# A change to a kernel

A Trainium2 kernel in Tile for eight cores. Each change is traced through the code before it is run; then its result is given, and at the end why.

## The reference

~~~python
import jax, jax.numpy as jnp
from jax import lax
import numpy as np
D_MODEL = 1024
BATCH = 1
SEQ = 512
DEPTH = 2
CHUNK = 64
SC_WIDTH = D_MODEL // 2
SC_KERNEL = 3
GLA_HEADS = 4
GLA_DK = D_MODEL // 2 // GLA_HEADS
GLA_DV = D_MODEL // GLA_HEADS
GLA_RANK = 16
GLA_GATE_NORM = 16.0
CF_KERNEL = 31
MLP_HIDDEN = 4 * D_MODEL
EPS = 1e-6
GLA_KEY = GLA_HEADS * GLA_DK
GLA_VAL = GLA_HEADS * GLA_DV
AB_SPLIT = (SC_WIDTH, SC_WIDTH, SC_WIDTH, GLA_KEY, GLA_KEY, GLA_VAL, GLA_VAL, GLA_RANK)
AB_IN = sum(AB_SPLIT)
AB_MIX = SC_WIDTH + GLA_VAL
kernel_name = "hybrid_shortconv_gla_conformer_trunk"
def rms_norm(x, g):
    xf = x.astype(jnp.float32)
    y = xf * lax.rsqrt(jnp.mean(jnp.square(xf), axis=-1, keepdims=True) + EPS)
    return (y * g.astype(jnp.float32)).astype(x.dtype)
def layer_norm(x, g, b):
    xf = x.astype(jnp.float32)
    mu = jnp.mean(xf, axis=-1, keepdims=True)
    xc = xf - mu
    y = xc * lax.rsqrt(jnp.mean(jnp.square(xc), axis=-1, keepdims=True) + EPS)
    return (y * g.astype(jnp.float32) + b.astype(jnp.float32)).astype(x.dtype)
def causal_depthwise_conv(x, w):
    K, C = w.shape
    return lax.conv_general_dilated(
        x, w[:, None, :].astype(x.dtype), window_strides=(1,), padding=[(K - 1, 0)],
        dimension_numbers=('NWC', 'WIO', 'NWC'), feature_group_count=C)
def split_cols(z, sizes):
    idx, acc = [], 0
    for s in sizes[:-1]:
        acc += s
        idx.append(acc)
    return jnp.split(z, idx, axis=-1)
def gla_chunked(q, k, v, gk, g_out, norm_g):
    B, T, _ = q.shape
    N = T // CHUNK
    out_dtype = v.dtype
    def heads(t, d):
        return t.reshape(B, N, CHUNK, GLA_HEADS, d).transpose(1, 0, 3, 2, 4).astype(jnp.float32)
    qh = heads(q, GLA_DK) * (GLA_DK ** -0.5)
    kh = heads(k, GLA_DK)
    vh = heads(v, GLA_DV)
    gh = heads(jax.nn.log_sigmoid(gk.astype(jnp.float32)) / GLA_GATE_NORM, GLA_DK)
    causal = jnp.tril(jnp.ones((CHUNK, CHUNK), dtype=bool))[None, None, :, :, None]
    def body(S, inp):
        qc, kc, vc, gc = inp
        b = jnp.cumsum(gc, axis=2)
        b_last = b[:, :, -1, :]
        o_inter = jnp.einsum('bhik,bhkv->bhiv', qc * jnp.exp(b), S)
        diff = b[:, :, :, None, :] - b[:, :, None, :, :]
        decay = jnp.where(causal, jnp.exp(jnp.minimum(diff, 0.0)), 0.0)
        attn = jnp.einsum('bhik,bhijk,bhjk->bhij', qc, decay, kc)
        o = o_inter + jnp.einsum('bhij,bhjv->bhiv', attn, vc)
        S_new = S * jnp.exp(b_last)[..., None] + jnp.einsum(
            'bhjk,bhjv->bhkv', kc * jnp.exp(b_last[:, :, None, :] - b), vc)
        return S_new, o
    S0 = jnp.zeros((B, GLA_HEADS, GLA_DK, GLA_DV), jnp.float32)
    _, o = lax.scan(body, S0, (qh, kh, vh, gh))
    o = o.transpose(1, 0, 3, 2, 4).reshape(B, T, GLA_HEADS, GLA_DV)
    o = rms_norm(o, norm_g) * jax.nn.silu(g_out.astype(jnp.float32).reshape(B, T, GLA_HEADS, GLA_DV))
    return o.reshape(B, T, GLA_VAL).astype(out_dtype)
def shortconv_gla_mixer(h, w_in, w_gk2, b_gk2, w_sc, gla_norm_g, w_out):
    z = h @ w_in
    sc_x, sc_b, sc_c, q, k, v, g_out, gk_lr = split_cols(z, AB_SPLIT)
    y_a = sc_b * causal_depthwise_conv(sc_c * sc_x, w_sc)
    gk = gk_lr @ w_gk2 + b_gk2
    y_b = gla_chunked(q, k, v, gk, g_out, gla_norm_g)
    return jnp.concatenate([y_a, y_b], axis=-1) @ w_out
def conformer_conv(h, w_pw1, b_pw1, w_dw, b_dw, ln_g, ln_b, w_pw2, b_pw2):
    u = h @ w_pw1 + b_pw1
    u1, u2 = jnp.split(u, 2, axis=-1)
    u = u1 * jax.nn.sigmoid(u2)
    d = causal_depthwise_conv(u, w_dw) + b_dw
    d = jax.nn.silu(layer_norm(d, ln_g, ln_b))
    return d @ w_pw2 + b_pw2
def setup_float32(seed: int = 0) -> dict:
    key = jax.random.key(0)
    ks = iter(jax.random.split(key, 32))
    ne = (DEPTH + 1) // 2
    no = DEPTH // 2
    D = D_MODEL
    def nrm(shape, scale):
        return jax.random.normal(next(ks), shape, jnp.float32) * scale
    def gain(shape):
        return 1.0 + nrm(shape, 0.02)
    return {
        "x": nrm((BATCH, SEQ, D), 1.0),
        "norm_mix_pre": gain((DEPTH, D)),
        "norm_mix_post": gain((DEPTH, D)),
        "norm_mlp_pre": gain((DEPTH, D)),
        "norm_mlp_post": gain((DEPTH, D)),
        "ab_w_in": nrm((ne, D, AB_IN), D ** -0.5),
        "gla_w_gk2": nrm((ne, GLA_RANK, GLA_KEY), GLA_RANK ** -0.5),
        "gla_b_gk2": nrm((ne, GLA_KEY), 0.01),
        "sc_w_conv": nrm((ne, SC_KERNEL, SC_WIDTH), SC_KERNEL ** -0.5),
        "gla_norm_g": gain((ne, GLA_DV)),
        "ab_w_out": nrm((ne, AB_MIX, D), AB_MIX ** -0.5),
        "cf_w_pw1": nrm((no, D, 2 * D), D ** -0.5),
        "cf_b_pw1": nrm((no, 2 * D), 0.01),
        "cf_w_dw": nrm((no, CF_KERNEL, D), CF_KERNEL ** -0.5),
        "cf_b_dw": nrm((no, D), 0.01),
        "cf_ln_g": gain((no, D)),
        "cf_ln_b": nrm((no, D), 0.01),
        "cf_w_pw2": nrm((no, D, D), D ** -0.5),
        "cf_b_pw2": nrm((no, D), 0.01),
        "mlp_w1": nrm((DEPTH, D, MLP_HIDDEN), D ** -0.5),
        "mlp_w2": nrm((DEPTH, MLP_HIDDEN, D), MLP_HIDDEN ** -0.5),
    }
def reference_float32(x, norm_mix_pre, norm_mix_post, norm_mlp_pre, norm_mlp_post,
              ab_w_in, gla_w_gk2, gla_b_gk2, sc_w_conv, gla_norm_g, ab_w_out,
              cf_w_pw1, cf_b_pw1, cf_w_dw, cf_b_dw, cf_ln_g, cf_ln_b, cf_w_pw2, cf_b_pw2,
              mlp_w1, mlp_w2):
    for layer in range(DEPTH):
        i = layer // 2
        h = rms_norm(x, norm_mix_pre[layer])
        if layer % 2 == 0:
            y = shortconv_gla_mixer(h, ab_w_in[i], gla_w_gk2[i], gla_b_gk2[i],
                                    sc_w_conv[i], gla_norm_g[i], ab_w_out[i])
        else:
            y = conformer_conv(h, cf_w_pw1[i], cf_b_pw1[i], cf_w_dw[i], cf_b_dw[i],
                               cf_ln_g[i], cf_ln_b[i], cf_w_pw2[i], cf_b_pw2[i])
        x = x + rms_norm(y, norm_mix_post[layer])
        h = rms_norm(x, norm_mlp_pre[layer])
        y = jnp.square(jax.nn.relu(h @ mlp_w1[layer])) @ mlp_w2[layer]
        x = x + rms_norm(y, norm_mlp_post[layer])
    return x
_drawn_inputs = setup_float32
def setup_float32(seed=0):
    import zlib
    import numpy as np
    out = dict(_drawn_inputs(seed))
    spreads = {}
    factors = {'norm_mix_post': 2.914,
     'norm_mlp_pre': 3.347,
     'norm_mlp_post': 10.866,
     'gla_b_gk2': 8.0,
     'gla_norm_g': 5.177,
     'cf_b_pw1': 8.0,
     'cf_b_dw': 5.486,
     'cf_ln_g': 24.762,
     'cf_ln_b': 49.831,
     'cf_b_pw2': 35.471}
    for name, (base, spread) in spreads.items():
        noise = np.random.default_rng([zlib.crc32(name.encode()), seed]).standard_normal(out[name].shape)
        drawn = base * np.exp(spread * noise) if base else spread * noise
        out[name] = __import__('jax').numpy.asarray(drawn.astype(out[name].dtype))
    for name, factor in factors.items():
        out[name] = (out[name] * factor).astype(out[name].dtype)
    return out
def setup_inputs():
    return {k: jnp.asarray(v).astype(jnp.bfloat16) for k, v in setup_float32(0).items()}
def reference(**inputs):
    out = reference_float32(**{k: v.astype(jnp.float32) for k, v in inputs.items()})
    return jax.tree.map(lambda v: v.astype(jnp.bfloat16), out)
~~~

## The kernel

This version passes the check below.

~~~python
import numpy as np
import concourse.tile as tile
import concourse.bass as bass
from concourse import mybir
BF = mybir.dt.bfloat16
F32 = mybir.dt.float32
A = mybir.ActivationFunctionType
Op = mybir.AluOpType
ALL = [list(range(8))]
EPS = 1e-6
def input_shard_spec():
    m = ("core_a", "core_b", "hbm")
    return {
        "mlp_w1": (None, None, m),
        "mlp_w2": (None, m, None),
        "cf_w_dw": (None, None, m),
        "cf_b_dw": (None, m),
    }
def kernel(tc, ins, outs):
    nc = tc.nc
    class Pinned:
        def __init__(self, eng):
            self.eng = eng
        def __getattr__(self, nm):
            f = getattr(self.eng, nm)
            def call(*a, **k):
                return tc.keep_in_program_order(f(*a, **k))
            return call
    V, S, P, T = Pinned(nc.vector), Pinned(nc.scalar), Pinned(nc.gpsimd), Pinned(nc.tensor)
    out = outs[0]
    pid = nc.sync.partition_id()
    half = pid // 4
    j = pid % 4
    ahalf = nc.scalar.partition_id() // 4
    vpid = nc.vector.partition_id()
    vj = vpid % 4
    flags_np = np.zeros((8, 128, 2), np.float32)
    flags_np[4:, :, 0] = 1.0
    flags_d = nc.inline_tensor(flags_np)
    ident_d = nc.inline_tensor(np.eye(128, dtype=np.float32))
    tri_np = np.zeros((128, 64), np.float32)
    for p in range(128):
        tri_np[p, (p % 64):] = 1.0
    tri_d = nc.inline_tensor(tri_np)
    import contextlib
    with contextlib.ExitStack() as st:
        sb = st.enter_context(tc.sbuf_pool(name="sb", bufs=1))
        pm = st.enter_context(tc.psum_pool(name="pm", bufs=4))
        px = st.enter_context(tc.psum_pool(name="px", bufs=2))
        py = st.enter_context(tc.psum_pool(name="py", bufs=1))
        alias = {"hf0_1": "hf0_0", "hf0_2": "hf0_0", "hf1_1": "hf1_0", "hf1_2": "hf1_0", "oall0": "w_p2", "oall1": "w1_0", "xc": "of", "sig": "sg", "hn": "u", "xt": "rsrc0", "junk2": "rsrc1", "onesf": "rdst0"}
        def tl(name, shape, dt=BF):
            return sb.tile(shape, dt, name=alias.get(name, name))
        def mm_bank(name="mm"):
            return pm.tile([128, 512], F32, name="mm")
        S.preload_act_table_set("natural_log_exp_and_others")
        L = nc.sync
        G = nc.gpsimd
        xt = tl("xt", [128, 2, 1024])
        L.dma_start(out=xt[:, 0], in_=ins["x"][0, bass.ds(half * 256, 128), :])
        S.dma_start(out=xt[:, 1], in_=ins["x"][0, bass.ds(ahalf * 256 + 128, 128), :])
        identf = tl("identf", [128, 128], F32)
        G.dma_start(out=identf[:], in_=ident_d[:])
        vrA = tl("vrA", [16, 128])
        G.memset(vrA[:], 0.0)
        G.dma_start(out=vrA[0:8, :], in_=ins["norm_mix_pre"][0:1, :].rearrange("l (c p) -> (l c) p", p=128))
        xh = tl("xh", [2, 1024])
        L.dma_start(out=xh[:], in_=ins["x"][0, 254:256, :])
        w_in = ins["ab_w_in"][0]
        def wcols(name, off, n, mul):
            t = tl(name, [128, 8, n])
            L.dma_start(out=t[:], in_=w_in[:, bass.ds(j * mul + off, n)].rearrange("(k p) c -> p k c", p=128))
            return t
        w_lr = tl("w_lr", [128, 8, 16])
        L.dma_start(out=w_lr[:], in_=w_in[:, 4608:4624].rearrange("(k p) c -> p k c", p=128))
        wgk2 = tl("wgk2", [16, 128])
        L.dma_start(out=wgk2[:], in_=ins["gla_w_gk2"][0, :, bass.ds(j * 128, 128)])
        L.dma_start(out=vrA[8:9, :], in_=ins["gla_b_gk2"][0:1, bass.ds(j * 128, 128)])
        w_k = wcols("w_k", 2048, 128, 128)
        w_v = wcols("w_v", 2560, 256, 256)
        w_q = wcols("w_q", 1536, 128, 128)
        vr = tl("vr", [128, 128])
        flags = tl("flags", [128, 2], F32)
        L.dma_start(out=flags[:], in_=flags_d[bass.ds(pid, 1)].rearrange("a p f -> (a p) f"))
        L.dma_start(out=vr[91:94, :], in_=ins["sc_w_conv"][0, :, bass.ds(j * 128, 128)])
        L.dma_start(out=vr[94:95, :], in_=ins["cf_b_pw1"][0:1, bass.ds(pid * 128, 128)])
        L.dma_start(out=vr[95:96, :], in_=ins["cf_b_pw1"][0:1, bass.ds(pid * 128 + 1024, 128)])
        w_g = wcols("w_g", 3584, 256, 256)
        w_sx = wcols("w_sx", 0, 128, 128)
        w_sc = wcols("w_sc", 1024, 128, 128)
        w_sb = wcols("w_sb", 512, 128, 128)
        tri = tl("tri", [128, 64], F32)
        G.dma_start(out=tri[:], in_=tri_d[:])
        for nm, r0 in (("norm_mix_pre", 0), ("norm_mix_post", 16), ("norm_mlp_pre", 32), ("norm_mlp_post", 48)):
            G.dma_start(out=vr[r0:r0 + 16, :], in_=ins[nm][:, :].rearrange("l (c p) -> (l c) p", p=128))
        for nm, r0, r in (("cf_ln_g", 64, 8), ("cf_ln_b", 72, 8), ("cf_b_pw2", 80, 8), ("gla_norm_g", 88, 2), ("gla_b_gk2", 90, 1)):
            src = ins[nm][:, 0:128 * r]
            G.dma_start(out=vr[r0:r0 + r, :], in_=src.rearrange("l (c p) -> (l c) p", p=128))
        G.dma_start(out=vr[96:97, :], in_=ins["cf_b_dw"][:, :])
        G.dma_start(out=vr[97:128, :], in_=ins["cf_w_dw"][0])
        bp2 = tl("bp2", [1, 1024])
        G.dma_start(out=bp2[:], in_=ins["cf_b_pw2"][:, :])
        w_o = tl("w_o", [128, 3, 1024])
        L.dma_start(out=w_o[:, 0], in_=ins["ab_w_out"][0, bass.ds(j * 128, 128), :])
        L.dma_start(out=w_o[:, 1:3], in_=ins["ab_w_out"][0, bass.ds(j * 256 + 512, 256), :].rearrange("(k p) c -> p k c", p=128))
        xr = tl("xr", [64, 1024])
        for h in range(2):
            L.dma_start(out=xr[h * 32:h * 32 + 32], in_=ins["x"][0, bass.ds(pid * 32 + h * 256, 32), :])
        def gate(t, src):
            if src is not None:
                P.tensor_copy(t, src)
        w1 = [tl(f"w1_{l}", [128, 8, 512]) for l in range(2)]
        w2 = [tl(f"w2_{l}", [128, 4, 1024]) for l in range(2)]
        w_p1 = tl("w_p1", [128, 2, 8, 128])
        w_p2 = tl("w_p2", [128, 8, 1024])
        def load_w1(l, src=None):
            for k in range(0, 8, 4):
                gate(w1[l][0:1, k, 0:1], src)
                L.dma_start(out=w1[l][:, k:k + 4], in_=ins["mlp_w1"][l, k * 128:(k + 4) * 128].rearrange("(k p) c -> p k c", p=128))
        def load_w2(l, src=None):
            for k in range(0, 4, 2):
                gate(w2[l][0:1, k, 0:1], src)
                L.dma_start(out=w2[l][:, k:k + 2], in_=ins["mlp_w2"][l, k * 128:(k + 2) * 128].rearrange("(k p) c -> p k c", p=128))
        def load_p1(src):
            for h in range(2):
                gate(w_p1[0:1, h, 0, 0:1], src)
                L.dma_start(out=w_p1[:, h], in_=ins["cf_w_pw1"][0, :, bass.ds(pid * 128 + h * 1024, 128)].rearrange("(k p) c -> p k c", p=128))
        def load_p2(src):
            for k in range(0, 8, 2):
                gate(w_p2[0:1, k, 0:1], src)
                L.dma_start(out=w_p2[:, k:k + 2], in_=ins["cf_w_pw2"][0, k * 128:(k + 2) * 128].rearrange("(k p) c -> p k c", p=128))
        ident = tl("ident", [128, 128])
        onesd = tl("onesd", [128, 128])
        V.memset(onesd[:], 1.0 / 1024)
        ones256 = tl("ones256", [128, 128])
        V.memset(ones256[:], 1.0 / 256)
        ones1 = tl("ones1", [1, 64])
        V.memset(ones1[:], 1.0)
        eps = tl("eps", [128, 1], F32)
        V.memset(eps[:], EPS)
        wz = tl("wz", [128, 512])
        V.memset(wz[:], 0.0)
        onesf = tl("onesf", [128, 256], F32)
        V.memset(onesf[:], 1.0)
        Gt = tl("Gt", [128, 257], F32)
        V.memset(Gt[:, 0:1], 0.0)
        c40 = tl("c40", [128, 1], F32)
        V.memset(c40[:], 40.0)
        vsel = tl("vsel", [128, 4], F32)
        V.memset(vsel[:], 0.0)
        vdum = tl("vdum", [128, 1], F32)
        V.tensor_copy(vdum[:], vsel[:, bass.ds(vj, 1)])
        ssq = tl("ssq", [128, 3], F32)
        KK = tl("KK", [128, 4, 4, 64])
        V.memset(KK[:], 0.0)
        def warm(n, rhs=None):
            d = mm_bank()
            for _ in range(n):
                T.matmul(d[:], lhsT=onesd[:], rhs=wz[:] if rhs is None else rhs, start=True, stop=True)
        warm(9)
        at = tl("at", [128, 2, 128])
        V.memset(at[:], 0.0)
        up = tl("up", [128, 30 + 512])
        V.memset(up[:, 0:30], 0.0)
        V.tensor_copy(ident[:], identf[:])
        vec = tl("vec", [128, 128], F32)
        vecb = tl("vecb", [128, 32])
        def bc(col, n=8, w=64):
            return vec[:, col:col + n].unsqueeze(2).broadcast_to([128, n, w])
        def bca(w):
            return veca[:, 0:8].unsqueeze(2).broadcast_to([128, 8, w])
        junk = tl("junk", [128, 1024])
        junk2 = tl("junk2", [128, 1024])
        rs = tl("rs", [128, 3], F32)
        hn = tl("hn", [128, 2, 1024])
        hh = tl("hh", [2, 1024])
        hT = tl("hT", [128, 8, 258])
        S.activation(junk[:], xt[:, 0], A.Square, accum_out=ssq[:, 0:1])
        V.scalar_tensor_tensor(out=junk2[:], in0=xt[:, 1], scalar=1.0, in1=xt[:, 1], op0=Op.mult, op1=Op.mult, accum_out=ssq[:, 1:2])
        S.activation(rs[:, 0:2], ssq[:, 0:2], A.Ln, scale=1.0 / 1024, bias=eps[:])
        S.activation(rs[:, 0:2], rs[:, 0:2], A.Exp, scale=-0.5)
        S.activation(junk[0:2], xh[:], A.Square, accum_out=ssq[0:2, 2:3])
        S.activation(rs[0:2, 2:3], ssq[0:2, 2:3], A.Ln, scale=1.0 / 1024, bias=eps[0:2])
        S.activation(rs[0:2, 2:3], rs[0:2, 2:3], A.Exp, scale=-0.5)
        vpa = px.tile([128, 16], BF, name="sm")
        T.transpose(vpa[:], vrA[:], ident[0:16, 0:16])
        veca = tl("veca", [128, 16], F32)
        V.tensor_copy(veca[:], vpa[:])
        for q in range(2):
            V.tensor_scalar(out=hn[:, q], in0=xt[:, q], scalar1=rs[:, q:q + 1], scalar2=None, op0=Op.mult)
        for q in range(2):
            tp = px.tile([128, 8, 128], BF, name="sm")
            for k in range(8):
                T.transpose(tp[:, k], hn[:, q, k * 128:(k + 1) * 128], ident[:])
            warm(2)
            V.tensor_tensor(out=hT[:, 0:5, 2 + q * 128:2 + (q + 1) * 128], in0=tp[:, 0:5], in1=veca[:, 0:5].unsqueeze(2).broadcast_to([128, 5, 128]), op=Op.mult)
            for k in range(5, 8):
                S.activation(hT[:, k, 2 + q * 128:2 + (q + 1) * 128], tp[:, k], A.Copy, scale=veca[:, k:k + 1])
        hr = hT[:, :, 2:258]
        def proj(o, w, c0=0, n=128, rhs=None):
            for k in range(8):
                T.matmul(o, lhsT=w[:, k, c0:c0 + n], rhs=(hr if rhs is None else rhs)[:, k], start=(k == 0), stop=(k == 7), skip_group_check=True)
            return o
        V.tensor_scalar(out=hh[:], in0=xh[:], scalar1=rs[0:2, 2:3], scalar2=flags[0:2, 0:1], op0=Op.mult, op1=Op.mult)
        lr_ps = proj(mm_bank()[0:16, 0:256], w_lr, 0, 16)
        lrT = tl("lrT", [16, 256])
        V.tensor_copy(lrT[:], lr_ps)
        gk_ps = mm_bank()[:, 0:256]
        T.matmul(gk_ps, lhsT=wgk2[:], rhs=lrT[:], start=True, stop=True)
        t1 = tl("t1", [128, 256], F32)
        xg = tl("xg", [128, 256], F32)
        S.activation(t1[:], gk_ps, A.Abs, bias=veca[:, 8:9])
        V.tensor_scalar(out=xg[:], in0=gk_ps, scalar1=veca[:, 8:9], scalar2=-160.0, op0=Op.add, op1=Op.max)
        S.activation(t1[:], t1[:], A.Exp, scale=-1.0)
        S.activation(t1[:], t1[:], A.Ln, bias=1.0)
        k_ps = proj(mm_bank()[:, 0:256], w_k)
        v_ps = mm_bank()[:].rearrange("p (b c) -> p b c", b=2)
        for tb in range(2):
            for k in range(8):
                T.matmul(v_ps[:, tb], lhsT=hr[:, k, tb * 128:(tb + 1) * 128], rhs=w_v[:, k], start=(k == 0), stop=(k == 7), skip_group_check=True)
        tph = px.tile([128, 8, 2], BF, name="sm")
        for k in range(8):
            T.transpose(tph[:, k], hh[:, k * 128:(k + 1) * 128], ident[0:2, 0:2])
        q_ps = proj(mm_bank()[:, 0:256], w_q)
        V.scalar_tensor_tensor(out=xg[:], in0=xg[:], scalar=0.0, in1=t1[:], op0=Op.min, op1=Op.subtract)
        V.tensor_tensor_scan(out=Gt[:, 1:257], data0=onesf[:], data1=xg[:], initial=0.0, op0=Op.mult, op1=Op.add)
        Gm = Gt[:, 1:257].rearrange("p (m i) -> p m i", i=16)
        ref = Gm[:, :, 7]
        refc = ref.rearrange("p (c s) -> p c s", c=4)
        gs = Gt[:, 0:256].rearrange("p (c i) -> p c i", i=64)[:, :, 0]
        ge = Gt[:, 1:257].rearrange("p (c i) -> p c i", i=64)[:, :, 63]
        D = tl("D", [128, 256], F32)
        sm = tl("sm_", [128, 132], F32)
        V.tensor_tensor(out=D[:].rearrange("p (m i) -> p m i", i=16), in0=Gm, in1=ref.unsqueeze(2).broadcast_to([128, 16, 16]), op=Op.subtract)
        Ek = tl("Ek", [128, 256], F32)
        S.activation(Ek[:], D[:], A.Exp, scale=-1.0 / 16)
        def c44(x):
            return x.unsqueeze(2).broadcast_to([128, 4, 4])
        def s4(o):
            return sm[:, o:o + 16].rearrange("p (c s) -> p c s", c=4)
        V.tensor_tensor(out=s4(32), in0=Gt[:, 256:257].unsqueeze(2).broadcast_to([128, 4, 4]), in1=refc, op=Op.subtract)
        V.tensor_tensor(out=s4(0), in0=refc, in1=c44(gs), op=Op.subtract)
        V.tensor_tensor(out=s4(16), in0=c44(ge), in1=refc, op=Op.subtract)
        V.tensor_copy(sm[:, 48:64], ref)
        V.tensor_tensor(out=sm[:, 128:132], in0=ge, in1=gs, op=Op.subtract)
        V.tensor_tensor(out=sm[:, 64:128].rearrange("p (c s r) -> p c s r", c=4, s=4), in0=refc.unsqueeze(3).broadcast_to([128, 4, 4, 4]), in1=refc.unsqueeze(2).broadcast_to([128, 4, 4, 4]), op=Op.subtract)
        V.tensor_scalar(out=sm[:, 64:128], in0=sm[:, 64:128], scalar1=0.0, scalar2=None, op0=Op.min)
        S.activation(sm[:], sm[:], A.Exp, scale=1.0 / 16)
        vsb = tl("vsb", [128, 2, 256])
        S.copy(vsb[:], v_ps)
        Eq = tl("Eq", [128, 256], F32)
        S.activation(Eq[:], D[:], A.Exp, scale=1.0 / 16)
        er, el, elE, erX, ec = sm[:, 0:16], sm[:, 16:32], sm[:, 32:48], sm[:, 48:64], sm[:, 128:132]
        dfac = sm[:, 64:128].rearrange("p (c s r) -> p c s r", c=4, s=4)
        def sub(x):
            return x[:].rearrange("p (m i) -> p m i", i=16)
        def b16(x):
            return x.unsqueeze(2).broadcast_to([128, 16, 16])
        kk = tl("kk", [128, 256])
        V.tensor_tensor(out=kk[:], in0=k_ps, in1=Ek[:], op=Op.mult)
        g_ps = mm_bank()[:].rearrange("p (b c) -> p b c", b=2)
        proj(g_ps[:, 0], w_g, 0)
        kdE = tl("kdE", [128, 256])
        V.tensor_tensor(out=sub(kdE), in0=sub(kk), in1=b16(elE), op=Op.mult)
        kd = tl("kd", [128, 256])
        V.tensor_tensor(out=sub(kd), in0=sub(kk), in1=b16(el), op=Op.mult)
        V.tensor_tensor(out=hT[:, :, 0:2], in0=tph[:], in1=bca(2), op=Op.mult)
        kk4 = kk[:].rearrange("p (c s i) -> p c s i", c=4, s=4)
        for s in range(2):
            P.tensor_tensor(out=KK[:, s, :, 0:16 * (s + 1)].rearrange("p c (s i) -> p c s i", i=16), in0=kk4[:, :, 0:s + 1],
                            in1=dfac[:, :, s, 0:s + 1].unsqueeze(3).broadcast_to([128, 4, s + 1, 16]), op=Op.mult)
        kdp = px.tile([128, 2, 128], BF, name="sm")
        for tb in range(2):
            T.transpose(kdp[:, tb], kdE[:, tb * 128:(tb + 1) * 128], ident[:])
        kdET = tl("kdET", [128, 2, 128])
        V.tensor_copy(kdET[:], kdp[:])
        kdp = px.tile([128, 2, 128], BF, name="sm")
        for tb in range(2):
            T.transpose(kdp[:, tb], kd[:, tb * 128:(tb + 1) * 128], ident[:])
        kdT = tl("kdT", [128, 2, 128])
        s_ps = py.tile([128, 256], F32, name="acc1")
        for tb in range(2):
            T.matmul(s_ps[:], lhsT=kdET[:, tb], rhs=vsb[:, tb], start=(tb == 0), stop=(tb == 1))
        Sout = tl("Sout", [128, 256])
        V.tensor_copy(Sout[:], s_ps[:])
        V.tensor_copy(kdT[:], kdp[:])
        vps = px.tile([128, 128], BF, name="sm")
        T.transpose(vps[:], vr[:], ident[:])
        S.copy(vec[:], vps[:])
        S.copy(vecb[:], vps[:, 96:128])
        dg3 = tl("dg3", [128, 3, 128])
        for i in range(3):
            P.tensor_scalar(out=dg3[:, i], in0=ident[:], scalar1=vec[:, 91 + i:92 + i], scalar2=None, op0=Op.mult)
        Srx = tl("Srx", [128, 8, 256])
        with tc.collective(replica_groups=ALL, shared_outs=[Srx[:]], sems=1) as cc:
            inc = cc.remote_dma_broadcast_einops(Srx[:], Sout[:], remote_sem=cc.sems[0], repeat="R p f -> S p R f")
            cc.wait_inc(cc.sems[0], inc, acquire=[Srx[:]])
        xres = tl("xres", [128, 8, 64], F32)
        xb2 = tl("xb2", [128, 8, 64])
        xg2 = tl("xg2", [128, 8, 64], F32)
        sq = tl("sq", [128, 8, 64])
        sqx = tl("sqx", [128, 8, 64])
        sx2 = tl("sx2", [128, 64], F32)
        st2 = tl("st2", [128, 8, 2, 64])
        yg = tl("yg", [128, 8, 64])
        ygg = tl("ygg", [128, 8, 64], F32)
        zz = tl("zz", [128, 8, 64], F32)
        tb_ = tl("tb_", [128, 8, 64], F32)
        lg = tl("lg", [128, 64], F32)
        r1 = tl("r1", [128, 64], F32)
        r1q = tl("r1q", [128, 64], F32)
        r2 = tl("r2", [128, 64], F32)
        m1 = tl("m1", [128, 64], F32)
        m2 = tl("m2", [128, 64], F32)
        HV = (slice(0, 4), slice(4, 8))
        def bk(r, n=4):
            return r[:].unsqueeze(1).broadcast_to([128, n, 64])
        def prep(gcol):
            S.activation(sqx[:], xres[:], A.Square)
            S.mul(xb2[:], xres[:], 2.0)
            if gcol is not None:
                V.tensor_tensor(out=xg2[:], in0=xres[:], in1=bc(gcol), op=Op.mult)
        def prep_pe():
            ps = px.tile([128, 64], F32, name="sm")
            for k in range(8):
                T.matmul(ps[:], lhsT=onesd[:], rhs=sqx[:, k], start=(k == 0), stop=(k == 7))
            S.copy(sx2[:], ps[:])
        def norms(ys2, gpost, gpre, nwarm=0):
            ps1 = px.tile([128, 64], F32, name="sm")
            if gpre is not None:
                ps2 = px.tile([128, 2, 64], F32, name="sm")
            for a, b, y in ys2:
                V.tensor_tensor(out=yg[:, a:b], in0=y, in1=bc(gpost + a, b - a), op=Op.mult)
                S.activation(sq[:, a:b], y, A.Square)
                if gpre is not None:
                    V.tensor_tensor(out=st2[:, a:b, 0], in0=xb2[:, a:b], in1=yg[:, a:b], op=Op.mult)
                    V.tensor_tensor(out=st2[:, a:b, 1], in0=yg[:, a:b], in1=yg[:, a:b], op=Op.mult)
                for k in range(a, b):
                    T.matmul(ps1[:], lhsT=onesd[:], rhs=sq[:, k], start=(k == 0), stop=(k == 7))
                if gpre is not None:
                    for k in range(a, b):
                        T.matmul(ps2[:], lhsT=onesd[:], rhs=st2[:, k], start=(k == 0), stop=(k == 7))
            S.activation(lg[:], ps1[:], A.Ln, bias=eps[:])
            S.activation(r1[:], lg[:], A.Exp, scale=-0.5)
            if gpre is None:
                return
            S.activation(r1q[:], lg[:], A.Exp, scale=-1.0)
            warm(nwarm, sq[:].rearrange("p k t -> p (k t)"))
            V.tensor_tensor(out=ygg[:], in0=yg[:], in1=bc(gpre), op=Op.mult)
            for h in range(2):
                P.tensor_tensor(out=zz[:, HV[h]], in0=ygg[:, HV[h]], in1=bk(r1), op=Op.mult)
            V.tensor_tensor(out=m1[:], in0=ps2[:, 0], in1=r1[:], op=Op.mult)
            V.tensor_tensor(out=m2[:], in0=ps2[:, 1], in1=r1q[:], op=Op.mult)
            V.tensor_tensor(out=m1[:], in0=m1[:], in1=sx2[:], op=Op.add)
            V.tensor_tensor(out=m1[:], in0=m1[:], in1=m2[:], op=Op.add)
            S.activation(r2[:], m1[:], A.Ln, bias=eps[:])
            S.activation(r2[:], r2[:], A.Exp, scale=-0.5)
        proj(g_ps[:, 1], w_g, 128)
        Sb = tl("Sb", [128, 3, 256])
        u02 = mm_bank()[:].rearrange("p (b c) -> p b c", b=2)
        u1 = mm_bank()[:, 0:256]
        T.matmul(u02[:, 0], lhsT=kdT[0:64, 0], rhs=vsb[0:64, 0], start=True, stop=True, skip_group_check=True)
        T.matmul(u1, lhsT=kdT[64:128, 0], rhs=vsb[64:128, 0], start=True, stop=True, skip_group_check=True)
        T.matmul(u02[:, 1], lhsT=kdT[0:64, 1], rhs=vsb[0:64, 1], start=True, stop=True, skip_group_check=True)
        qq = tl("qq", [128, 256])
        V.scalar_tensor_tensor(out=qq[:], in0=q_ps, scalar=float(128 ** -0.5), in1=Eq[:], op0=Op.mult, op1=Op.mult)
        for s in range(2, 4):
            V.tensor_tensor(out=KK[:, s, :, 0:16 * (s + 1)].rearrange("p c (s i) -> p c s i", i=16), in0=kk4[:, :, 0:s + 1],
                            in1=dfac[:, :, s, 0:s + 1].unsqueeze(3).broadcast_to([128, 4, s + 1, 16]), op=Op.mult)
        qb = tl("qb", [128, 256])
        V.tensor_tensor(out=sub(qb), in0=sub(qq), in1=b16(er), op=Op.mult)
        qx = tl("qx", [128, 256])
        V.tensor_tensor(out=sub(qx), in0=sub(qq), in1=b16(erX), op=Op.mult)
        V.tensor_copy(Sb[:, 0], u02[:, 0])
        V.scalar_tensor_tensor(out=Sb[:, 1], in0=Sb[:, 0], scalar=ec[:, 1:2], in1=u1, op0=Op.mult, op1=Op.add)
        V.scalar_tensor_tensor(out=Sb[:, 2], in0=Sb[:, 1], scalar=ec[:, 2:3], in1=u02[:, 1], op0=Op.mult, op1=Op.add)
        sgt = tl("sgt", [128, 2, 256], F32)
        S.activation(sgt[:], g_ps, A.Relu, bias=c40[:])
        S.activation(sgt[:], sgt[:], A.Exp, scale=-1.0, bias=c40[:])
        S.activation(sgt[:], sgt[:], A.Ln, bias=1.0)
        S.activation(sgt[:], sgt[:], A.Exp, scale=-1.0)
        sx = proj(mm_bank()[:, 0:258], w_sx, rhs=hT)
        sxs = tl("sxs", [128, 258], F32)
        S.copy(sxs[:], sx)
        at_ps = px.tile([128, 2, 64], F32, name="sm")
        for c in range(4):
            pb = (c % 2) * 64
            for s in range(4):
                T.matmul(at_ps[pb:pb + 64, c // 2, s * 16:(s + 1) * 16], lhsT=KK[:, s, c], rhs=qq[:, c * 64 + s * 16:c * 64 + (s + 1) * 16], start=True, stop=True)
        for h in range(2):
            hp = slice(h * 64, h * 64 + 64)
            V.tensor_tensor(out=at[hp, :, hp], in0=at_ps[hp], in1=tri[hp].unsqueeze(1).broadcast_to([64, 2, 64]), op=Op.mult)
        sc = proj(mm_bank()[:, 0:258], w_sc, rhs=hT)
        o_ps = [py.tile([128, 256], F32, name=f"acc{b}") for b in range(2)]
        for b in range(2):
            for tb in range(2):
                T.matmul(o_ps[b][:, tb * 128:(tb + 1) * 128], lhsT=vsb[:, tb, b * 128:(b + 1) * 128], rhs=at[:, tb], start=(tb == 0), stop=False, skip_group_check=True)
                for c in (2 * tb, 2 * tb + 1):
                    if c:
                        T.matmul(o_ps[b][:, c * 64:(c + 1) * 64], lhsT=Sb[:, c - 1, b * 128:(b + 1) * 128], rhs=qb[:, c * 64:(c + 1) * 64], start=False, stop=False, skip_group_check=True)
        load_w1(0, Srx[0:1, 0, 0:1])
        load_w2(0, Srx[0:1, 0, 0:1])
        Sin = tl("Sin", [128, 256])
        V.tensor_scalar(out=Sin[:], in0=Srx[:, bass.ds(vj, 1), :].rearrange("p a f -> p (a f)"), scalar1=flags[:, 0:1], scalar2=None, op0=Op.mult)
        for b in range(2):
            T.matmul(o_ps[b][:], lhsT=Sin[:, b * 128:(b + 1) * 128], rhs=qx[:], start=False, stop=True, skip_group_check=True)
        sg = tl("sg", [128, 2, 256], F32)
        for b in range(2):
            V.scalar_tensor_tensor(out=sg[:, b], in0=g_ps[:, b], scalar=vec[:, 88 + b:89 + b], in1=sgt[:, b], op0=Op.mult, op1=Op.mult)
        osq = tl("osq", [128, 2, 256])
        of = tl("of", [128, 2, 256], F32)
        for b in range(2):
            S.activation(osq[:, b], o_ps[b][:], A.Square)
        for b in (1, 0):
            V.tensor_tensor(out=of[:, b], in0=o_ps[b][:], in1=sg[:, b], op=Op.mult)
        oms = px.tile([128, 256], F32, name="sm")
        for b in range(2):
            T.matmul(oms[:], lhsT=ones256[:], rhs=osq[:, b], start=(b == 0), stop=(b == 1))
        cx = tl("cx", [128, 258])
        V.tensor_tensor(out=cx[:], in0=sc, in1=sxs[:], op=Op.mult)
        orr = tl("orr", [128, 256], F32)
        S.activation(orr[:], oms[:], A.Ln, bias=eps[:])
        S.activation(orr[:], orr[:], A.Exp, scale=-0.5)
        sbp = proj(mm_bank()[:, 0:256], w_sb)
        sbs = tl("sbs", [128, 256], F32)
        S.copy(sbs[:], sbp)
        ya = mm_bank()[:, 0:256]
        for i in range(3):
            T.matmul(ya, lhsT=dg3[:, i], rhs=cx[:, i:i + 256], start=(i == 0), stop=(i == 2))
        ys = tl("ys", [128, 3, 256])
        for b in range(2):
            V.tensor_tensor(out=ys[:, 1 + b], in0=of[:, b], in1=orr[:], op=Op.mult)
        V.tensor_tensor(out=ys[:, 0], in0=ya, in1=sbs[:], op=Op.mult)
        nag = [0]
        def fused(ys2, gpost, gpre, gnext, nwarm):
            n = nag[0]
            nag[0] += 1
            hs = [tl(f"hs{n}_{h}", [128, 4, 64]) for h in range(2)]
            hf = [tl(f"hf{h}_{n}", [128, 8, 4, 64]) for h in range(2)]
            with tc.collective(replica_groups=ALL, shared_outs=[hf[0][:], hf[1][:]], sems=2) as cc:
                norms(ys2, gpost, gpre, nwarm)
                for h in range(2):
                    V.tensor_tensor(out=zz[:, HV[h]], in0=zz[:, HV[h]], in1=xg2[:, HV[h]], op=Op.add)
                    V.tensor_tensor(out=hs[h][:], in0=zz[:, HV[h]], in1=bk(r2), op=Op.mult)
                    inc = cc.remote_dma_broadcast_einops(hf[h][:], hs[h][:], remote_sem=cc.sems[h], repeat="R p k t -> S p R k t")
                for h in range(2):
                    cc.wait_inc(cc.sems[h], inc, acquire=[hf[h][:]])
            def after():
                V.tensor_tensor(out=tb_[:], in0=yg[:], in1=bk(r1, 8), op=Op.mult)
                V.tensor_tensor(out=xres[:], in0=xres[:], in1=tb_[:], op=Op.add)
                prep(gnext)
            return hf, after
        PIECES = ((0, 4), (4, 6), (6, 8))
        def reduce_scatter(make, l):
            accs = [py.tile([128, 4, 64], F32, name=f"acc{h}") for h in range(2)]
            src = [tl(f"rsrc{i}", [128, 8, b - a, 64]) for i, (a, b) in enumerate(PIECES)]
            dst = [tl(f"rdst{i}", [128, 8, b - a, 64]) for i, (a, b) in enumerate(PIECES)]
            with tc.collective(replica_groups=ALL, shared_outs=[d[:] for d in dst], sems=len(PIECES)) as cc:
                incs = []
                for i, (a, b) in enumerate(PIECES):
                    for cb in range(a, b):
                        ps = mm_bank()
                        make(cb, ps)
                        o, pv = src[i][:, :, cb - a], ps[:].rearrange("p (s t) -> p s t", s=8)
                        if cb % 2:
                            S.copy(o, pv)
                        else:
                            V.tensor_copy(o, pv)
                    incs.append(cc.remote_dma_broadcast_einops(dst[i][:], src[i][:], remote_sem=cc.sems[i], rearrange="R p S c t -> S p R c t"))
                for i, (a, b) in enumerate(PIECES):
                    cc.wait_inc(cc.sems[i], incs[i], acquire=[dst[i][:]])
                    if i == 2:
                        accs.append(pm.tile([128, 4, 64], F32, name="mm"))
                    for r in range(8):
                        T.matmul(accs[i][:, 0:b - a], lhsT=ident[:], rhs=dst[i][:, r], start=(r == 0), stop=(r == 7), skip_group_check=True)
            return [(a, b, accs[i][:, 0:b - a]) for i, (a, b) in enumerate(PIECES)], dst[-1]
        def mlp(l, hf, after):
            u = sb.tile([128, 4, 512], BF, name="u")
            banks = [mm_bank() for _ in range(4)]
            for h in range(2):
                if h:
                    after()
                for hb in range(4):
                    for k in range(4):
                        T.matmul(banks[hb][:], lhsT=w1[l][:, 4 * h + k, hb * 128:(hb + 1) * 128], rhs=hf[h][:, :, k, :], start=(h == 0 and k == 0), stop=(h == 1 and k == 3))
            for hb in range(4):
                ur = sb.tile([128, 512], F32, name="ur", bufs=2)
                for t in ((0, 512),) if hb < 3 else ((0, 256), (256, 512)):
                    t = slice(*t)
                    S.activation(ur[:, t], banks[hb][:, t], A.Relu)
                    V.tensor_tensor(out=u[:, hb, t], in0=ur[:, t], in1=ur[:, t], op=Op.mult)
            def make(cb, ps):
                if cb == 1:
                    prep_pe()
                for hb in range(4):
                    T.matmul(ps[:], lhsT=w2[l][:, hb, cb * 128:(cb + 1) * 128], rhs=u[:, hb], start=(hb == 0), stop=(hb == 3))
            return reduce_scatter(make, l)
        xrp = px.tile([128, 8, 64], BF, name="sm")
        for k in range(8):
            T.transpose(xrp[:, k], xr[:, k * 128:(k + 1) * 128], ident[0:64, 0:64])
        accs = [py.tile([128, 4, 2, 32], F32, name=f"acc{h}") for h in range(2)]
        osrc = [tl(f"osrc{i}", [128, 8, 4, 32]) for i in range(2)]
        odst = [tl(f"odst{i}", [128, 8, 4, 32]) for i in range(2)]
        with tc.collective(replica_groups=ALL, shared_outs=[d[:] for d in odst], sems=2) as cc:
            for i in range(2):
                for c2 in range(2):
                    ps = mm_bank()
                    for c in range(2):
                        cb = 4 * i + 2 * c2 + c
                        for b in (1, 2, 0):
                            T.matmul(ps[:, c * 256:(c + 1) * 256], lhsT=w_o[:, b, cb * 128:(cb + 1) * 128], rhs=ys[:, b], start=(b == 1), stop=(b == 0))
                    pv = ps[:].rearrange("p (c s t) -> p c s t", c=2, s=8)
                    ov = osrc[i][:, :, 2 * c2:2 * c2 + 2].rearrange("p s c t -> p c s t")
                    if c2:
                        S.copy(ov, pv)
                    else:
                        V.tensor_copy(ov, pv)
                inc = cc.remote_dma_broadcast_einops(odst[i][:], osrc[i][:], remote_sem=cc.sems[i], rearrange="R p S c t -> S p R c t")
            V.tensor_copy(xres[:], xrp[:])
            prep(32)
            warm(4)
            prep_pe()
            warm(2)
            for i in range(2):
                cc.wait_inc(cc.sems[i], inc, acquire=[odst[i][:]])
                for h in range(2):
                    for r in range(4):
                        T.matmul(accs[i][:, :, h], lhsT=ident[:], rhs=odst[i][:, 4 * h + r], start=(r == 0), stop=(r == 3), skip_group_check=True)
        hf, after = fused([(4 * i, 4 * i + 4, x[:].rearrange("p c h t -> p c (h t)")) for i, x in enumerate(accs)], 16, 32, 8, 18)
        load_p1(hf[0][0:1, 0, 0, 0:1])
        load_p2(hf[0][0:1, 0, 0, 0:1])
        diag = tl("diag", [128, 31, 128])
        def after_diag():
            after()
            for k in range(0, 31, 8):
                n = min(8, 31 - k)
                P.tensor_tensor(out=diag[:, k:k + n], in0=ident[:].unsqueeze(1).broadcast_to([128, n, 128]), in1=vecb[:, 1 + k:1 + k + n].unsqueeze(2).broadcast_to([128, n, 128]), op=Op.mult)
        ysum, last = mlp(0, hf, after_diag)
        load_w1(1, last[0:1, 0, 0, 0:1])
        hf, after = fused(ysum, 48, 8, 40, 18)
        ups = [mm_bank(), mm_bank()]
        for h in range(2):
            for q in (1, 0):
                for k in range(4):
                    T.matmul(ups[q][:], lhsT=w_p1[:, q, 4 * h + k], rhs=hf[h][:, :, k, :], start=(h == 0 and k == 0), stop=(h == 1 and k == 3))
        sig = tl("sig", [128, 2, 8, 32], F32)
        late = after
        def tv(ps, h):
            return ps[:].rearrange("p (r h t) -> p h r t", r=8, h=2)[:, h]
        cps = [mm_bank(), mm_bank()]
        dsrc = tl("dsrc", [128, 8, 2, 32])
        ddst = tl("ddst", [128, 8, 64])
        with tc.collective(replica_groups=ALL, shared_outs=[ddst[:]], sems=1) as cc:
            for h in range(2):
                S.activation(sig[:, h], tv(ups[1], h), A.Sigmoid, bias=vec[:, 95:96])
                V.scalar_tensor_tensor(out=up[:, 30 + 256 * h:286 + 256 * h].rearrange("p (r t) -> p r t", t=32), in0=tv(ups[0], h), scalar=vec[:, 94:95], in1=sig[:, h], op0=Op.add, op1=Op.mult)
            S.preload_act_table_set("natural_log_exp_and_others")
            late()
            for h in range(2):
                if h:
                    prep_pe()
                for k in range(31):
                    T.matmul(cps[h][:, 0:256], lhsT=diag[:, k], rhs=up[:, 256 * h + k:256 * h + k + 256], start=(k == 0), stop=(k == 30))
                V.tensor_scalar(out=dsrc[:, :, h], in0=cps[h][:, 0:256].rearrange("p (s t) -> p s t", s=8), scalar1=vec[:, 96:97], scalar2=None, op0=Op.add)
            inc = cc.remote_dma_broadcast_einops(ddst[:], dsrc[:].rearrange("p s h t -> p s (h t)"), remote_sem=cc.sems[0], rearrange="R p S t -> S p R t")
            cc.wait_inc(cc.sems[0], inc, acquire=[ddst[:]])
        load_w2(1, ddst[0:1, 0, 0:1])
        warm(3)
        mu = px.tile([128, 64], F32, name="sm")
        for k in range(8):
            T.matmul(mu[:], lhsT=onesd[:], rhs=ddst[:, k], start=(k == 0), stop=(k == 7))
        warm(3)
        xc = tl("xc", [128, 8, 64], F32)
        vps_ = px.tile([128, 64], F32, name="sm")
        for h in range(2):
            V.tensor_tensor(out=xc[:, HV[h]], in0=ddst[:, HV[h]], in1=mu[:].unsqueeze(1).broadcast_to([128, 4, 64]), op=Op.subtract)
            S.activation(sq[:, HV[h]], xc[:, HV[h]], A.Square)
            for k in range(4 * h, 4 * h + 4):
                T.matmul(vps_[:], lhsT=onesd[:], rhs=sq[:, k], start=(k == 0), stop=(k == 7))
        V.tensor_tensor(out=xc[:, HV[0]], in0=xc[:, HV[0]], in1=bc(64, 4), op=Op.mult)
        P.tensor_tensor(out=xc[:, HV[1]], in0=xc[:, HV[1]], in1=bc(68, 4), op=Op.mult)
        S.activation(r1[:], vps_[:], A.Ln, bias=eps[:])
        S.activation(r1[:], r1[:], A.Exp, scale=-0.5)
        accs = [py.tile([128, 4, 64], F32, name=f"acc{h}") for h in range(2)]
        for c in range(8):
            T.matmul(accs[c // 4][:, c % 4], lhsT=bp2[:, c * 128:(c + 1) * 128], rhs=ones1[:], start=(c % 4 == 0), stop=False, skip_group_check=True)
        warm(5)
        sl = tl("sl", [128, 8, 64])
        for h in range(2):
            E = P if h else V
            E.tensor_tensor(out=xc[:, HV[h]], in0=xc[:, HV[h]], in1=bk(r1), op=Op.mult)
            E.tensor_tensor(out=xc[:, HV[h]], in0=xc[:, HV[h]], in1=bc(72 + 4 * h, 4), op=Op.add)
            S.activation(sl[:, HV[h]], xc[:, HV[h]], A.Silu)
            for c in range(8):
                for k in range(4 * h, 4 * h + 4):
                    T.matmul(accs[c // 4][:, c % 4], lhsT=w_p2[:, k, c * 128:(c + 1) * 128], rhs=sl[:, k], start=False, stop=(k == 7), skip_group_check=True)
        S.preload_act_table_set("natural_log_exp_and_others")
        hf, after = fused([(4 * i, 4 * i + 4, x[:]) for i, x in enumerate(accs)], 24, 40, None, 18)
        ysum, _ = mlp(1, hf, after)
        norms(ysum, 56, None)
        xo = tl("xo", [128, 8, 64])
        oall = [tl(f"oall{h}", [64, 8, 512]) for h in range(2)]
        orow = [tl(f"orow{h}", [64, 512]) for h in range(2)]
        with tc.collective(replica_groups=ALL, shared_outs=[oall[0][:], oall[1][:]], sems=2) as cc:
            for h in range(2):
                V.tensor_tensor(out=tb_[:, HV[h]], in0=yg[:, HV[h]], in1=bk(r1), op=Op.mult)
                V.tensor_tensor(out=xo[:, HV[h]], in0=xres[:, HV[h]], in1=tb_[:, HV[h]], op=Op.add)
                ops = px.tile([64, 4, 128], BF, name="sm")
                for k in range(4):
                    T.transpose(ops[:, k], xo[:, 4 * h + k], ident[:])
                V.tensor_copy(orow[h][:], ops[:].rearrange("p k c -> p (k c)"))
                inc = cc.remote_dma_broadcast_einops(oall[h][:], orow[h][:], remote_sem=cc.sems[h], repeat="R p f -> S p R f")
            for h in range(2):
                cc.wait_inc(cc.sems[h], inc, acquire=[oall[h][:]])
        for h in range(2):
            for q in range(2):
                (L if q else S).dma_start(out=out[0, q * 256:(q + 1) * 256, h * 512:(h + 1) * 512].rearrange("(r t) c -> t r c", t=32), in_=oall[h][q * 32:(q + 1) * 32])
~~~

## The check

Each version is built for the chip and then run in the instruction-level simulator with its race detector on. The run must end, and the outputs must be finite and agree with the reference within bounds. A version can fail by a data race, a semaphore race, a deadlock, NaN or inf, wrong values, a read of memory that it has not written, or a refusal by the build. The simulator fills memory that was never written with NaN and refuses most reads of bytes that still belong to an earlier tile. Tile gives a tile its slot at its first write; tiles of one tag take their slots in the order in which the code first writes them, while other ready work may be reordered; a deadlock over slots is found when the kernel is built.

## Change 1, to the kernel above

~~~diff
--- before.py
+++ after.py
@@ -42,6 +42,10 @@
     for p in range(128):
         tri_np[p, (p % 64):] = 1.0
     tri_d = nc.inline_tensor(tri_np)
+    fold_np = np.zeros((128, 32), np.float32)
+    for p in range(128):
+        fold_np[p, p % 32] = 1.0
+    fold_d = nc.inline_tensor(fold_np)
     import contextlib
     with contextlib.ExitStack() as st:
         sb = st.enter_context(tc.sbuf_pool(name="sb", bufs=1))
@@ -91,6 +95,9 @@
         w_sb = wcols("w_sb", 512, 128, 128)
         tri = tl("tri", [128, 64], F32)
         G.dma_start(out=tri[:], in_=tri_d[:])
+        foldf = tl("foldf", [128, 32], F32)
+        G.dma_start(out=foldf[:], in_=fold_d[:])
+        fold = tl("fold", [128, 32])
         for nm, r0 in (("norm_mix_pre", 0), ("norm_mix_post", 16), ("norm_mlp_pre", 32), ("norm_mlp_post", 48)):
             G.dma_start(out=vr[r0:r0 + 16, :], in_=ins[nm][:, :].rearrange("l (c p) -> (l c) p", p=128))
         for nm, r0, r in (("cf_ln_g", 64, 8), ("cf_ln_b", 72, 8), ("cf_b_pw2", 80, 8), ("gla_norm_g", 88, 2), ("gla_b_gk2", 90, 1)):
@@ -450,7 +457,7 @@
                 V.tensor_tensor(out=xres[:], in0=xres[:], in1=tb_[:], op=Op.add)
                 prep(gnext)
             return hf, after
-        PIECES = ((0, 4), (4, 6), (6, 8))
+        PIECES = ((0, 4), (4, 6), (6, 7), (7, 8))
         def reduce_scatter(make, l):
             accs = [py.tile([128, 4, 64], F32, name=f"acc{h}") for h in range(2)]
             src = [tl(f"rsrc{i}", [128, 8, b - a, 64]) for i, (a, b) in enumerate(PIECES)]
@@ -459,8 +466,16 @@
                 incs = []
                 for i, (a, b) in enumerate(PIECES):
                     for cb in range(a, b):
-                        ps = mm_bank()
-                        make(cb, ps)
+                        if cb == 0:
+                            pre = [mm_bank(), mm_bank()]
+                            for hbs in (range(3), range(3, 4)):
+                                for q in range(2):
+                                    make(q, pre[q], hbs)
+                        elif cb > 1:
+                            ps = mm_bank()
+                            make(cb, ps, range(4))
+                        if cb < 2:
+                            ps = pre[cb]
                         o, pv = src[i][:, :, cb - a], ps[:].rearrange("p (s t) -> p s t", s=8)
                         if cb % 2:
                             S.copy(o, pv)
@@ -469,7 +484,7 @@
                     incs.append(cc.remote_dma_broadcast_einops(dst[i][:], src[i][:], remote_sem=cc.sems[i], rearrange="R p S c t -> S p R c t"))
                 for i, (a, b) in enumerate(PIECES):
                     cc.wait_inc(cc.sems[i], incs[i], acquire=[dst[i][:]])
-                    if i == 2:
+                    if i >= 2:
                         accs.append(pm.tile([128, 4, 64], F32, name="mm"))
                     for r in range(8):
                         T.matmul(accs[i][:, 0:b - a], lhsT=ident[:], rhs=dst[i][:, r], start=(r == 0), stop=(r == 7), skip_group_check=True)
@@ -489,10 +504,10 @@
                     t = slice(*t)
                     S.activation(ur[:, t], banks[hb][:, t], A.Relu)
                     V.tensor_tensor(out=u[:, hb, t], in0=ur[:, t], in1=ur[:, t], op=Op.mult)
-            def make(cb, ps):
-                if cb == 1:
+            def make(cb, ps, hbs):
+                if cb == 2:
                     prep_pe()
-                for hb in range(4):
+                for hb in hbs:
                     T.matmul(ps[:], lhsT=w2[l][:, hb, cb * 128:(cb + 1) * 128], rhs=u[:, hb], start=(hb == 0), stop=(hb == 3))
             return reduce_scatter(make, l)
         xrp = px.tile([128, 8, 64], BF, name="sm")
@@ -529,12 +544,11 @@
         hf, after = fused([(4 * i, 4 * i + 4, x[:].rearrange("p c h t -> p c (h t)")) for i, x in enumerate(accs)], 16, 32, 8, 18)
         load_p1(hf[0][0:1, 0, 0, 0:1])
         load_p2(hf[0][0:1, 0, 0, 0:1])
-        diag = tl("diag", [128, 31, 128])
+        diag = tl("diag", [128, 31, 32])
         def after_diag():
             after()
-            for k in range(0, 31, 8):
-                n = min(8, 31 - k)
-                P.tensor_tensor(out=diag[:, k:k + n], in0=ident[:].unsqueeze(1).broadcast_to([128, n, 128]), in1=vecb[:, 1 + k:1 + k + n].unsqueeze(2).broadcast_to([128, n, 128]), op=Op.mult)
+            P.tensor_copy(fold[:], foldf[:])
+            P.tensor_tensor(out=diag[:], in0=fold[:].unsqueeze(1).broadcast_to([128, 31, 32]), in1=vecb[:, 1:32].unsqueeze(2).broadcast_to([128, 31, 32]), op=Op.mult)
         ysum, last = mlp(0, hf, after_diag)
         load_w1(1, last[0:1, 0, 0, 0:1])
         hf, after = fused(ysum, 48, 8, 40, 18)
@@ -547,7 +561,8 @@
         late = after
         def tv(ps, h):
             return ps[:].rearrange("p (r h t) -> p h r t", r=8, h=2)[:, h]
-        cps = [mm_bank(), mm_bank()]
+        cps = [mm_bank() for _ in range(4)]
+        cev = tl("cev", [128, 4, 512])
         dsrc = tl("dsrc", [128, 8, 2, 32])
         ddst = tl("ddst", [128, 8, 64])
         with tc.collective(replica_groups=ALL, shared_outs=[ddst[:]], sems=1) as cc:
@@ -555,21 +570,28 @@
                 S.activation(sig[:, h], tv(ups[1], h), A.Sigmoid, bias=vec[:, 95:96])
                 V.scalar_tensor_tensor(out=up[:, 30 + 256 * h:286 + 256 * h].rearrange("p (r t) -> p r t", t=32), in0=tv(ups[0], h), scalar=vec[:, 94:95], in1=sig[:, h], op0=Op.add, op1=Op.mult)
             S.preload_act_table_set("natural_log_exp_and_others")
-            late()
-            for h in range(2):
-                if h:
-                    prep_pe()
-                for k in range(31):
-                    T.matmul(cps[h][:, 0:256], lhsT=diag[:, k], rhs=up[:, 256 * h + k:256 * h + k + 256], start=(k == 0), stop=(k == 30))
-                V.tensor_scalar(out=dsrc[:, :, h], in0=cps[h][:, 0:256].rearrange("p (s t) -> p s t", s=8), scalar1=vec[:, 96:97], scalar2=None, op0=Op.add)
+            for t in range(31):
+                for g in range(4):
+                    c = t % 4
+                    T.matmul(cps[g][32 * c:32 * c + 32, :], lhsT=diag[32 * g:32 * g + 32, t, :], rhs=up[32 * g:32 * g + 32, t:t + 512],
+                             start=(t < 4), stop=(t >= 27), skip_group_check=True, tile_position=(32 * g, 32 * c))
+            for g in range(4):
+                if g % 2:
+                    S.copy(cev[:, g], cps[g][:])
+                else:
+                    V.tensor_copy(cev[:, g], cps[g][:])
+            dps = py.tile([128, 512], F32, name="acc0")
+            for g in range(4):
+                T.matmul(dps[32 * g:32 * g + 32, :], lhsT=fold[:], rhs=cev[:, g], start=True, stop=True, skip_group_check=True, tile_position=(0, 32 * g))
+            V.tensor_scalar(out=dsrc[:].rearrange("p s h t -> p h s t"), in0=dps[:].rearrange("p (h s t) -> p h s t", h=2, s=8), scalar1=vec[:, 96:97], scalar2=None, op0=Op.add)
             inc = cc.remote_dma_broadcast_einops(ddst[:], dsrc[:].rearrange("p s h t -> p s (h t)"), remote_sem=cc.sems[0], rearrange="R p S t -> S p R t")
             cc.wait_inc(cc.sems[0], inc, acquire=[ddst[:]])
+        warm(6)
         load_w2(1, ddst[0:1, 0, 0:1])
-        warm(3)
         mu = px.tile([128, 64], F32, name="sm")
         for k in range(8):
             T.matmul(mu[:], lhsT=onesd[:], rhs=ddst[:, k], start=(k == 0), stop=(k == 7))
-        warm(3)
+        warm(4)
         xc = tl("xc", [128, 8, 64], F32)
         vps_ = px.tile([128, 64], F32, name="sm")
         for h in range(2):
@@ -579,22 +601,25 @@
                 T.matmul(vps_[:], lhsT=onesd[:], rhs=sq[:, k], start=(k == 0), stop=(k == 7))
         V.tensor_tensor(out=xc[:, HV[0]], in0=xc[:, HV[0]], in1=bc(64, 4), op=Op.mult)
         P.tensor_tensor(out=xc[:, HV[1]], in0=xc[:, HV[1]], in1=bc(68, 4), op=Op.mult)
-        S.activation(r1[:], vps_[:], A.Ln, bias=eps[:])
-        S.activation(r1[:], r1[:], A.Exp, scale=-0.5)
+        rl = tl("rl", [128, 64], F32)
+        S.activation(rl[:], vps_[:], A.Ln, bias=eps[:])
+        S.activation(rl[:], rl[:], A.Exp, scale=-0.5)
         accs = [py.tile([128, 4, 64], F32, name=f"acc{h}") for h in range(2)]
         for c in range(8):
             T.matmul(accs[c // 4][:, c % 4], lhsT=bp2[:, c * 128:(c + 1) * 128], rhs=ones1[:], start=(c % 4 == 0), stop=False, skip_group_check=True)
-        warm(5)
+        warm(8)
         sl = tl("sl", [128, 8, 64])
         for h in range(2):
             E = P if h else V
-            E.tensor_tensor(out=xc[:, HV[h]], in0=xc[:, HV[h]], in1=bk(r1), op=Op.mult)
+            E.tensor_tensor(out=xc[:, HV[h]], in0=xc[:, HV[h]], in1=bk(rl), op=Op.mult)
             E.tensor_tensor(out=xc[:, HV[h]], in0=xc[:, HV[h]], in1=bc(72 + 4 * h, 4), op=Op.add)
             S.activation(sl[:, HV[h]], xc[:, HV[h]], A.Silu)
             for c in range(8):
                 for k in range(4 * h, 4 * h + 4):
                     T.matmul(accs[c // 4][:, c % 4], lhsT=w_p2[:, k, c * 128:(c + 1) * 128], rhs=sl[:, k], start=False, stop=(k == 7), skip_group_check=True)
         S.preload_act_table_set("natural_log_exp_and_others")
+        late()
+        prep_pe()
         hf, after = fused([(4 * i, 4 * i + 4, x[:]) for i, x in enumerate(accs)], 24, 40, None, 18)
         ysum, _ = mlp(1, hf, after)
         norms(ysum, 56, None)
~~~

### Trace

1. Hunks in order.
   - `fold_np`, `fold_d`: a 128x32 constant. `foldf` (F32, 128 B per partition) is loaded on the gpsimd queue; `fold` (BF, 64 B) is declared.
   - `PIECES` becomes four, so there are four semaphores and tags `rsrc0..3`, `rdst0..3`. `make` takes `hbs`; `cb` 0 and 1 share two `mm` banks `pre`. Pieces 2 and 3 both take an `mm` bank as accumulator, and `prep_pe` moves to `cb == 2`.
   - `diag` shrinks to [128,31,32], and `after_diag` fills `fold` and `diag`.
   - `cps` becomes four banks, with `cev` [128,4,512] BF and `dps` on tag `acc0`. The convolution uses `tile_position`.
   - `late()` and the `prep_pe()` of that stage move behind the `w_p2` matmuls; `r1` becomes `rl` in the layer norm; warm counts change.

2. Space. `diag` falls from 7936 to 1984 bytes per partition. New are `cev` 4096, `foldf` 128, `fold` 64 and `rl` 256, or 4544. `rsrc2` and `rdst2` fall from 2048 to 1024 each; `rsrc3` and `rdst3` add 1024 each. The total goes down. PSUM stays at 4 + 2 + 2 banks, and `dps` is exactly 2 KiB, so no new bank is needed.

3. Constants. `fold[p, m]` is 1 where p % 32 == m. `foldf` is written by `G.dma_start` and read by `P.tensor_copy(fold[:], foldf[:])`; the next P instruction reads `fold`. Both names are tracked tiles in SBUF, legal for gpsimd. `vecb` is `vps[:, 96:128]`, so column 1+t is row 97+t of `vr`, tap t of `cf_w_dw`. Hence `diag[32g+i, t, m]` is the tap t weight of channel 32g+i where i == m, else 0.

4. First MLP matmuls. The four `banks` fill all `mm` slots. `pre[0]` is first written at q=0, hb=0 and needs slot 0, released by the Relu of `banks[0]`; `pre[1]` needs slot 1. The PE order is q0 hb0-2, q1 hb0-2, q0 hb3, q1 hb3. Could the PE wait on something S does later? All Relus precede the first `S.copy` of this phase in S order, and V squares each after its Relu. `u` is complete without any of these matmuls. `start` occurs at hb=0 and `stop` at hb=3 for each bank, and the two open groups lie in different banks. No cycle and no lost sum.

5. Remaining `mm` slots. cb2 takes s2, cb3 s3, cb4..7 take s0..s3, piece 2 takes s0, piece 3 takes s1, and the `warm` bank in `norms` takes s2. Each `ps` is released by its S or V copy, none of which waits on an accumulator. For piece 3, (7,8), `accs[3][:, 0:1]` is [128,1,64]; `norms` multiplies by `bc(gpost+7, 1)`, and k=7 gives the stop. `accs` holds two `py` tiles and then appends at i=2 and i=3, so index i is right.

6. Semaphores. `sems=len(PIECES)` is 4. Piece i sends with `cc.sems[i]` and waits on `incs[i]`, its own increment. `last` is `rdst3`, shape [128,8,1,64], and `last[0:1, 0, 0, 0:1]` is inside it. With c of size 1 the pattern `"R p S c t -> S p R c t"` still matches five names. How the collective finds its semaphores is not printed; the count grows by one in a call.

7. `prep_pe` at cb 2 reads `sqx`, written by `prep` inside `after()` at h=1, which precedes it. `sx2` is read only in the next `norms`. Closed.

8. Convolution, by hand. t=0: c=0, g=0..3 write `cps[g][0:32]` with `start`. t=3: c=3, `cps[g][96:128]` with `start`. t=15: c=3, no flags. t=27..30: c=3,0,1,2 with `stop`, once per quadrant. By the Trainium skill's PSUM page, `first_mm` clears only the bank in the quadrants written, so four groups in four quadrants are independent. The moving slice `t:t+512` ends at 542 for t=30, the width of `up`. Row tile 32g matches the operands' start, column tile 32c the output's start.

9. Do row tiles collide? The skill's PSUM page says different row tiles must not write one bank × quadrant at once. Row tile g writes only `cps[g]`, and each `cps` is a separate `mm` bank. Column tiles may share a bank. What of earlier full-array writes to those slots, such as the `warm` bank without a reader? The first convolution matmul needs `up`, which needs S and V reads of `ups`, issued after that warm. The tensor engine page says matmuls complete in program order, so the warm write has landed. Closed by the data dependency on `up`.

10. Slots for `cps`: four slots are needed at once. Pieces 2 and 3 were released by `norms`, `warm` had ended, and `ups` is released by the sigmoid and the V instruction, both before the convolution and neither needing `cps`. The next `mm` tile is `warm(6)`, after the `cev` copies. No cycle.

11. Fold. `cps[g][32c+m]` is the partial sum for channel 32g+m over taps t % 4 == c. `fold` as lhsT (K=128, M=32) adds over c, into `dps[32g+m]`. The positions (0, 32g) are four column tiles of one row tile, sharing one bank in separate quadrants. All 128 partitions and 512 columns are written. `acc0` was last read in `fused`; the layer norm's `accs[0]` is first written after V reads `dps`. Closed.

12. Order of columns. Column 256h + 32s + t of `dps` goes to `dsrc[:, s, h, t]` by the two rearranges, the layout written before. The bias remains `vec[:, 96:97]`. One tensor input lies in PSUM and the output is SBUF.

13. Precision. `cev` rounds four partial sums to BF before an F32 sum. Each error is about 2^-9 of a partial, near that of `dsrc`, which is BF anyway. This adds noise of similar size and no systematic error.

14. Moved `late()`. It reads `yg` and `r1` from the second `fused`. Is either overwritten between? The layer norm now writes `rl`; `yg` is next written in the third `fused`, after `late()`. `sq` is rewritten by the layer norm, but `late` does not read it. `prep(40)` writes `sqx`, `xb2` and `xg2` before `prep_pe` reads the first and that `fused` reads the other two, and `prep_pe` writes `sx2`. Without the rename, `r1` would have been wrong; with it the step closes.

15. `sm` slots: `mu`, `vps_`, then the `prep_pe` tile in `mu`'s slot, then `ps1` and `ps2`. V frees `mu`, S frees `vps_` when writing `rl`, and S copies `sx2`. Each reader is ahead of the next need. S and V in `late` wait only on earlier work; the second preload precedes Square and the multiply.

16. No fault was found. The riskiest access is the row-tiled convolution writing PSUM, closed by `cps[g]` giving each row tile its own bank and by `start=(t < 4)` per quadrant. Residual doubt lies in unseen builder rules for tile positions at partition 96 and in the collective's extra semaphore. The forecast is a pass.

Verdict before the run: it passes the check (chance of passing: 82 in 100).

### Result

The version passed the check.

## Why change 1 passed

A near version gave wrong values:

~~~text
AssertionError: relative error 1.757878e+01 > 2e-2
assert 17.57878370736132 < 0.02
~~~

From that version to this one:

~~~diff
--- before.py
+++ after.py
@@ -602,6 +602,7 @@
         V.tensor_tensor(out=xc[:, HV[0]], in0=xc[:, HV[0]], in1=bc(64, 4), op=Op.mult)
         P.tensor_tensor(out=xc[:, HV[1]], in0=xc[:, HV[1]], in1=bc(68, 4), op=Op.mult)
-        S.activation(r1[:], vps_[:], A.Ln, bias=eps[:])
-        S.activation(r1[:], r1[:], A.Exp, scale=-0.5)
+        rl = tl("rl", [128, 64], F32)
+        S.activation(rl[:], vps_[:], A.Ln, bias=eps[:])
+        S.activation(rl[:], rl[:], A.Exp, scale=-0.5)
         accs = [py.tile([128, 4, 64], F32, name=f"acc{h}") for h in range(2)]
         for c in range(8):
@@ -611,5 +612,5 @@
         for h in range(2):
             E = P if h else V
-            E.tensor_tensor(out=xc[:, HV[h]], in0=xc[:, HV[h]], in1=bk(r1), op=Op.mult)
+            E.tensor_tensor(out=xc[:, HV[h]], in0=xc[:, HV[h]], in1=bk(rl), op=Op.mult)
             E.tensor_tensor(out=xc[:, HV[h]], in0=xc[:, HV[h]], in1=bc(72 + 4 * h, 4), op=Op.add)
             S.activation(sl[:, HV[h]], xc[:, HV[h]], A.Silu)
~~~

Deferring `late()` lengthens the life of `r1`. The second `fused` writes `r1`, and `late()`, bound by `late = after`, still has to read it in `V.tensor_tensor(out=tb_[:], in0=yg[:], in1=bk(r1, 8), op=Op.mult)`.

In the earlier kernel that read came before the convolution, so the layer norm could reuse `r1` safely. After the change `late()` stands behind the `w_p2` matmuls, with the layer norm's `Ln` and `Exp` between the write and the read. The line `rl = tl("rl", [128, 64], F32)` and the three uses of `rl` keep the MLP scale intact. `yg` also survives: its next write is in the third `fused`, after `late()`.

The near version differs only in these lines. It writes the layer norm's reciprocal deviation into `r1`, so `late()` scales `yg` by the wrong statistic. The wrong `xres` then feeds `prep(40)`, `prep_pe()` and the final residual. The accesses are ordered and the values finite, which fits an error of 17.58 against 0.02 and no race report.

The deciding rule comes from the code: a reused buffer must not be rewritten before its last deferred reader.

The trace in hindsight. The forecast was right. Step 14 decided it: it asked whether `yg` or `r1` is overwritten before the moved `late()`, and said that without the rename `r1` would have been wrong. The near run confirms exactly that. Step 16 ranked the row-tiled convolution as riskiest; its bank-per-row-tile reason in steps 8 and 9 holds by the code and the Trainium skill's PSUM page, and a chip run of it is not run. Steps 6 and 16 left open the unseen builder rules for tile positions at partition 96 and for four semaphores; the pass settles both for this build and simulator. Step 13's precision estimate was a judgement, and the pass supports it for these inputs.

To carry over. When a deferred closure such as `late()` is moved past other work, list every buffer that it reads and check that nothing in between rewrites one of them under the same name.
